# A change to a kernel

A Trainium2 kernel in Tile. Each change is traced through the code before it is run; then its result is given, and at the end why.

## The inputs

From the reference program:

~~~python
D_MODEL = 1024
BATCH = 1
SEQ = 256
DEPTH = 1
CHUNK = 64
Q_BLOCK = 128
MIX_WIDTH = D_MODEL
POOL_WIDTH = MIX_WIDTH // 2
POOL_WINDOWS = (2, 4, 8, 16)
POOL_GROUPS = len(POOL_WINDOWS)
POOL_GROUP_DIM = POOL_WIDTH // POOL_GROUPS
ATTN_WIDTH = MIX_WIDTH - POOL_WIDTH
DIFF_HEAD_DIM = 64
V_HEAD_DIM = 2 * DIFF_HEAD_DIM
N_DIFF_HEADS = ATTN_WIDTH // V_HEAD_DIM
IN_WIDTH = POOL_WIDTH + 3 * ATTN_WIDTH
D_FF = 2816
CONV_WIDTH = 3
ROPE_THETA = 10000.0
EPS = 1e-6
D_MIX = 2 * D_MODEL
SSD_WIDTH = D_MIX // 2
SSD_HEAD_DIM = 64
SSD_HEADS = SSD_WIDTH // SSD_HEAD_DIM
SSD_GROUPS = 2
SSD_STATE = 128
SSD_CONV = 4
SSD_XBC = SSD_WIDTH + 2 * SSD_GROUPS * SSD_STATE
ML_WIDTH = D_MIX - SSD_WIDTH
ML_HEADS = 8
ML_HEAD_DIM = ML_WIDTH // ML_HEADS
ML_CONV = 4
IN_COLS = (SSD_WIDTH + SSD_XBC + SSD_HEADS) + (4 * ML_WIDTH + 2 * ML_HEADS)
MOE_GROUPS = 4
EXPERTS_PER_GROUP = 8
N_EXPERTS = MOE_GROUPS * EXPERTS_PER_GROUP
TOP_K = 2
D_EXPERT = D_MODEL // 2
STAB_INIT = -1e30
def setup_inputs(seed=0):
    out = dict(first_inputs(seed))
    for name, value in second_inputs(seed + 1).items():
        if name != "x":
            out[name + "_2"] = value
    return out
def setup_inputs(seed=0):
    import zlib
    import numpy as np
    out = dict(_drawn_inputs(seed))
    spreads = {}
    factors = {'lambda_k2': 4.926,
     'conv_b': 2.695,
     'ml_conv_b_2': 3.43,
     'ml_i_bias_2': 64.0,
     'ml_norm_w_2': 12.517,
     'router_e_b_2': 24.151,
     'norm_f_w_2': 8.023,
     'lambda_q1': 3.803,
     'ssd_conv_b_2': 4.544,
     'ssd_norm_w_2': 4.34,
     'norm2_w_2': 3.085,
     'router_g_b_2': 5.183}
    for name, (base, spread) in spreads.items():
        noise = np.random.default_rng([zlib.crc32(name.encode()), seed]).standard_normal(out[name].shape)
        drawn = base * np.exp(spread * noise) if base else spread * noise
        out[name] = __import__('jax').numpy.asarray(drawn.astype(out[name].dtype))
    for name, factor in factors.items():
        out[name] = (out[name] * factor).astype(out[name].dtype)
    return out
~~~

## The kernel

This version passes the check below. Parts that the changes do not touch are left out, as marked.

~~~python
import contextlib
import math
from contextlib import ExitStack
import numpy as np
import concourse.bass as bass
import concourse.tile as tile
from concourse import mybir
F32 = mybir.dt.float32
F32R = mybir.dt.float32r
BF16 = mybir.dt.bfloat16
I32 = mybir.dt.int32
U32 = mybir.dt.uint32
# ... lines 13 to 15 left out
PSUM = bass.MemoryType.PSUM
# ... lines 17 to 20 left out
T = 256
D = 1024
KC = 8
NG = 22
LAG = 4
# ... lines 26 to 29 left out
NE = 32
CAP = 32
GR = 4
# ... lines 33 to 35 left out
HD_V = 12
# ... lines 37 to 76 left out
class Kern:
# ... lines 78 to 94 left out
    def prep_to(self, h, parts=1, between=None):
        nc = self.nc
        while self.prepped <= min(h, N_HALF - 1):
# ... lines 98 to 100 left out
            hi = self.hp.tile([128, 8, 128], F32R, tag=f"whi{i % 3}", name=f"whi{i}")
            lo = self.hp.tile([128, 8, 128], F32R, tag=f"wlo{i % 3}", name=f"wlo{i}")
# ... lines 103 to 118 left out
    def mm3(self, ps, w, j, x, start, stop):
        nc = self.nc
        hi, lo = w
        xh, xl = x
# ... lines 123 to 125 left out
    def gemm_tile(self, ps, i, xs, start=True, stop=True, first=0, between=None):
# ... lines 127 to 131 left out
    def gemm_late(self, ps, i, xs, after=None):
        hi, lo = self.weights(i, 1)
# ... lines 134 to 142 left out
        for _ in range(n):
# ... lines 144 to 150 left out
    def split(self, pool, tag, src, scale, hi_eng=None):
        nc = self.nc
        n = src.shape[-1]
        hi = pool.tile([128, n], F32R, tag=tag + "h", name=f"{tag}h{self.uid()}")
        lo = pool.tile([128, n], F32R, tag=tag + "l", name=f"{tag}l{self.uid()}")
# ... lines 156 to 158 left out
        else:
            nc.scalar.activation(hi, src, AF.Copy, scale=scale)
            nc.vector.scalar_tensor_tensor(
                lo, in0=src, scalar=scale, in1=hi.bitcast(F32), op0=ALU.mult, op1=ALU.subtract
# ... lines 163 to 203 left out
    def sq_add(self, acc, k, src, scale=None):
# ... lines 205 to 273 left out
        self.ident = self.idr.bitcast(F32)
# ... lines 275 to 315 left out
    def block1(self):
        nc, tc = self.nc, self.tc
        st = ExitStack()
        keep = st.enter_context(tc.tile_pool(name="keep", bufs=1))
        sa = ExitStack()
        bp = sa.enter_context(tc.tile_pool(name="b1", bufs=1))
        b2 = sa.enter_context(tc.tile_pool(name="b1d", bufs=2))
        pg = st.enter_context(tc.tile_pool(name="pg", bufs=2, space=PSUM))
        pt = st.enter_context(tc.tile_pool(name="pt", bufs=2, space=PSUM))
# ... lines 325 to 327 left out
        bp.tile([128, 24], F32, name="offb")
# ... lines 329 to 393 left out
        def scores(g, S):
            q, k = rot["q", g], rot["k", g]
            def step(qb, half):
                c0, L = (0, 128) if qb == 0 else (128, 256)
# ... lines 398 to 408 left out
        def softmax(g, S):
# ... lines 410 to 418 left out
            for r in range(4):
                for qb in range(2):
                    c0, L = (0, 128) if qb == 0 else (128, 256)
# ... lines 422 to 429 left out
            at = bp.tile([128, 2, 384], F32, tag="at", name=f"at{g}")
            for hh in range(2):
                for qb in range(2):
                    c0, L = (0, 128) if qb == 0 else (128, 256)
# ... lines 434 to 440 left out
        def turn(g, at):
            aT = []
            for hh in range(2):
                tp = pt.tile([128, 512], F32, tag="t", name=f"atp{g}{hh}")
                for b in range(3):
                    nc.tensor.transpose(tp[:, b * 128 : b * 128 + 128], at[:, hh, b * 128 : b * 128 + 128], self.ident)
                t = bp.tile([128, 3, 128], F32, name=f"aT{2 * g + hh}")
                nc.scalar.activation(t, tp[:, 0:384].rearrange("p (a b) -> p a b", a=3), AF.Copy)
                aT.append(t)
            return aT
# ... lines 451 to 503 left out
        S = psc.tile([128, 4, 512], F32, tag="S", name="S0")
# ... lines 505 to 508 left out
        S = psc.tile([128, 4, 512], F32, tag="S", name="S1")
# ... lines 510 to 513 left out
        for i in range(4):
            hi, lo = self.weights(HD_V + i)
            hi = hi.rearrange("p (a c) b -> p a (c b)", a=2)
            lo = lo.rearrange("p (a c) b -> p a (c b)", a=2)
            for u in range(2):
                kx = 2 * i + u
                for b in range(2):
                    sl = slice(b * 128, b * 128 + 128)
                    xh, xl = xg[kx][0][:, sl], xg[kx][1][:, sl]
# ... lines 523 to 562 left out
        def heads_out(hp, ot):
            tp = pt.tile([128, 2, T], F32, tag="t", name=f"otp{hp}")
# ... lines 565 to 607 left out
        bp = st.enter_context(tc.tile_pool(name="b1f", bufs=1))
        b2 = st.enter_context(tc.tile_pool(name="b1fd", bufs=2))
# ... lines 610 to 621 left out
        def conv(j):
# ... lines 623 to 636 left out
            sg = b2.tile([128, T], F32, tag="sg", name=f"sg{j}")
# ... lines 638 to 640 left out
            hi = bp.tile([128, T], F32R, tag="ah", name=f"ah{j}", bufs=LAG + 3)
            lo = bp.tile([128, T], F32R, tag="al", name=f"al{j}", bufs=LAG + 3)
# ... lines 643 to 696 left out
    def block2(self):
        nc, tc = self.nc, self.tc
        st = ExitStack()
        bp = st.enter_context(tc.tile_pool(name="b2", bufs=1))
        b2 = st.enter_context(tc.tile_pool(name="b2d", bufs=2))
        pg = st.enter_context(tc.tile_pool(name="pg2", bufs=2, space=PSUM))
        pt = st.enter_context(tc.tile_pool(name="pt2", bufs=2, space=PSUM))
        sm_ = ExitStack()
        pm = sm_.enter_context(tc.tile_pool(name="pm2", bufs=4, space=PSUM, side="right"))
        xh = self.xh2
# ... lines 707 to 741 left out
        def norms():
            for m in range(8):
                for i in range(2):
                    scale = self.c("g_fin", m) if i else 1.0
# ... lines 746 to 801 left out
        def v_step(ch, i):
# ... lines 803 to 805 left out
            hi, lo = self.weights(idx)
            idx += 1
            hi = hi.rearrange("p (a c) b -> p a (c b)", a=2)
            lo = lo.rearrange("p (a c) b -> p a (c b)", a=2)
# ... lines 810 to 817 left out
            if i == 3:
                for b in range(2):
                    nc.scalar.activation(
                        va[b][:, 4 * ch : 4 * ch + 4, 0:128], vps[b].rearrange("p (h d) -> p h d", h=4), AF.Copy,
                        scale=rt2[:, b : b + 1],
# ... lines 823 to 846 left out
        def gates1():
            tp = pt.tile([128, 512], F32, tag="t", name="dtT")
            for b in range(2):
                nc.tensor.transpose(tp[:, b * 32 : b * 32 + 32], dti[0:32, b * 128 : b * 128 + 128], self.ident[0:32, 0:32])
            for b in range(2):
                nc.vector.tensor_scalar(raw[:, b, :], tp[:, b * 32 : b * 32 + 32], rt2[:, b : b + 1], None, op0=ALU.mult)
            nc.vector.tensor_tensor(X[:, :, 0:16], raw[:, :, 0:16], self.c("dtb", 0, 16).unsqueeze(1).broadcast_to([128, 2, 16]), ALU.add)
            nc.vector.scalar_tensor_tensor(
                X[:, :, 16:24], in0=raw[:, :, 24:32], scalar=-1.0,
                in1=self.c("fb", 0, 8).unsqueeze(1).broadcast_to([128, 2, 8]), op0=ALU.mult, op1=ALU.subtract,
            )
            nc.vector.tensor_tensor(ig, raw[:, :, 16:24], self.c("ib", 0, 8).unsqueeze(1).broadcast_to([128, 2, 8]), ALU.add)
# ... lines 859 to 861 left out
            nc.scalar.activation(ye, Xa, AF.Exp, scale=-1.0)
# ... lines 863 to 877 left out
            nc.vector.scalar_tensor_tensor(
                V[:, :, 0:16], in0=spl[:, :, 0:16], scalar=-1.0, in1=an.unsqueeze(1).broadcast_to([128, 2, 16]),
# ... lines 880 to 882 left out
        def split_rows(p0, p1, src, scale):
            nc.scalar.activation(RH[p0:p1, :], src, AF.Copy, scale=scale)
            nc.vector.scalar_tensor_tensor(
                RL[p0:p1, :], in0=src, scalar=scale, in1=RH[p0:p1, :].bitcast(F32), op0=ALU.mult, op1=ALU.subtract
            )
        def gates2():
# ... lines 889 to 900 left out
            nc.vector.tensor_tensor(tmc, C[:, 2, 0:16], C[:, 0, 0:16], ALU.subtract)
            nc.vector.tensor_copy(F_[:, 0, :], C[:, 0, 16:24])
            nc.vector.tensor_tensor(F_[:, 1, :], C[:, 1, 16:24], C[:, 2, 16:24], ALU.add)
            nc.vector.tensor_tensor(e_s, ig, F_, ALU.subtract)
        cm_ = []
        def gates3():
            ep = pt.tile([128, 512], F32, tag="t", name="ep")
            for b in range(2):
                nc.tensor.matmul(
                    ep[32:40, b * 128 : b * 128 + 128], e_s[:, b, :], self.ident, start=True, stop=True, skip_group_check=True
                )
            er = b2.tile([128, T], F32, tag="pr", name="er")
            nc.vector.tensor_copy(er[32:40, :], ep[32:40, 0:T])
# ... lines 914 to 917 left out
        def gates4():
            cmp_ = pt.tile([128, 512], F32, tag="t", name="cmp")
            for b in range(2):
                nc.tensor.transpose(cmp_[:, b * 8 : b * 8 + 8], cm_[0][32:40, b * 128 : b * 128 + 128], self.ident[32:40, 32:40])
            nc.vector.tensor_tensor(mt, F_, cmp_[:, 0:16].rearrange("p (a b) -> p a b", a=2), ALU.add)
        def blocks(ps, lhs, rhs):
            for sb in range(2):
                o = slice(0, 256) if sb == 0 else slice(256, 384)
# ... lines 926 to 930 left out
        def states():
            for g in range(2):
# ... lines 933 to 935 left out
                nc.scalar.activation(t, ps[:, 0:384], AF.Copy)
                CB.append(t)
        xdt_ = bp.tile([128, 2, 16, 64], F32, tag="xdt", name="xdt")
        def steps(hf):
            for b in range(2):
                ps = pt.tile([128, 512], F32, tag="t", name=f"xt{b}{hf}")
                for j in range(4):
                    c = 4 * hf + j
                    nc.tensor.transpose(ps[:, j * 128 : j * 128 + 128], xbc[2 + c // 2][:, c % 2, b * 128 : b * 128 + 128], self.ident)
                nc.vector.tensor_tensor(
                    xdt_[:, b, 8 * hf : 8 * hf + 8, :], ps.rearrange("p (h d) -> p h d", h=8),
                    spl[:, b, 8 * hf : 8 * hf + 8].unsqueeze(2).broadcast_to([128, 8, 64]), ALU.mult,
# ... lines 948 to 980 left out
        def rows(ps, p0, p1, i):
            for h, r in enumerate((RH, RL)):
                nc.tensor.matmul(
                    ps[:, 0:T], self.idr[p0:p1, p0 + i : p0 + i + 1].broadcast_to([p1 - p0, 128]), r[p0:p1, :],
                    start=(h == 0), stop=(h == 1), skip_group_check=True,
                )
        def decay(name, ps0, s0, ps1, s1, off):
            ar = scratch("ar")
            for b, (p_, s_) in enumerate(((ps0, s0), (ps1, s1))):
# ... lines 990 to 997 left out
        def ssd_decay(j):
            Ws = []
            for u in range(2):
                h = 2 * j + u
                cb = pt.tile([128, 512], F32, tag="t", name=f"cbc{h}")
                rows(cb, 0, 16, h)
# ... lines 1004 to 1008 left out
        def ssd_pair(j, Ws):
            yp = pm.tile([128, 512], F32, tag="m", name=f"yp{j}")
            for b in range(2):
                for u in range(2):
                    h = 2 * j + u
                    o = slice(64 * u, 64 * u + 64)
                    r = slice(128 * b, 256)
# ... lines 1016 to 1023 left out
        def ml_weights(h):
            cb = pt.tile([128, 512], F32, tag="t", name=f"ncm{h}")
            rows(cb, 32, 40, h)
# ... lines 1027 to 1032 left out
        def ml_head(h, W):
# ... lines 1034 to 1037 left out
            nc.scalar.activation(num[:, :, h, 0:129], np_[:, :, 0:129], AF.Copy)
        gacc = [e5[:, 1536 + 256 * g : 1792 + 256 * g] for g in range(2)]
        Ws = ssd_decay(0)
        for i in range(4):
            ps = pg.tile([128, 2, T], F32, tag="g", name=f"z{i}")
            if i == 3:
                m = nc.scalar.activation(em, mt, AF.Exp, scale=-1.0)
                self.behind(m, self.silu)
            for s in range(2):
                j = 2 * i + s
                nxt = ssd_decay(j + 1) if j < 7 else ml_weights(0)
                self.gemm_tile(ps[:, s, :], idx, xh)
# ... lines 1050 to 1068 left out
        def head_norms(h0, n):
            hs = slice(h0, h0 + n)
# ... lines 1071 to 1086 left out
        def head_out(h):
            tp = pt.tile([128, 512], F32, tag="t", name=f"ht{h}")
            for b in range(2):
                nb = num[:, b, h, 0:128]
                nc.vector.tensor_scalar(nb, nb, mv[:, b, h, 0:1], rs[:, b, h : h + 1], op0=ALU.subtract, op1=ALU.mult)
                nc.tensor.transpose(tp[:, b * 128 : b * 128 + 128], nb, self.ident)
            pr = b2.tile([128, T], F32, tag="pr", name=f"pr{h}")
            nc.vector.scalar_tensor_tensor(pr, in0=so[h // 2][:, h % 2, :], scalar=1.0, in1=tp[:, 0:256], op0=ALU.add, op1=ALU.mult)
# ... lines 1095 to 1104 left out
        for i in range(4):
            ps = pg.tile([128, 2, T], F32, tag="g", name=f"o{i}")
            for s in range(2):
                h = 2 * i + s
                nxt = ml_weights(h + 1) if h < 7 else None
                self.gemm_tile(ps[:, s, :], idx, xh, between=None if nxt else lambda: ml_head(h, Ws))
# ... lines 1111 to 1114 left out
            oh = b2.tile([128, 2, T], F32, tag="u", name=f"oh{i}")
            nc.vector.tensor_tensor(oh, ps, rhb, ALU.mult)
            so.append(bp.tile([128, 2, T], F32, tag=f"xbc{2 + i}", name=f"so{i}"))
            nc.scalar.activation(so[i], oh, AF.Tanh)
# ... lines 1119 to 1135 left out
        pa = self.ctx.enter_context(tc.tile_pool(name="pacc", bufs=1, space=PSUM, side="right"))
        self.accb = [pa.tile([128, 2, T], F32, name=f"eacc{c}") for c in range(4)]
        acc = self.acc = [self.accb[c // 2][:, c % 2, :] for c in range(8)]
        idx = HD_WO2
        early = set()
        for m in range(8):
            res = []
            for r in RES[m]:
                ys = b2.tile([128, 2, T], F32R, tag="u", name=f"ysp{r}")
                nc.scalar.activation(ys[:, 0, :], x2[:, r, :], AF.Copy)
                nc.gpsimd.tensor_tensor(ys[:, 1, :], x2[:, r, :], ys[:, 0, :].bitcast(F32), ALU.subtract)
# ... lines 1147 to 1158 left out
        st.close()
        self.mix = mix
    def block3(self, st):
        nc, tc = self.nc, self.tc
        mix = self.mix
        mo = self.moe
        pt = st.enter_context(tc.tile_pool(name="pt3", bufs=2, space=PSUM))
        pr = st.enter_context(tc.tile_pool(name="pr3", bufs=1, space=PSUM))
        self.H = mo.tile([128, 2, D], F32, name="H")
        H = self.H.rearrange("p b (c two n) -> p b two c n", two=2, n=128)
# ... lines 1169 to 1175 left out
        def tail(p, xr, at=None):
# ... lines 1177 to 1179 left out
            at = p % 4 if at is None else at
            for b in range(2):
                bs = slice(b * 128, b * 128 + 128)
                nc.tensor.transpose(hp_[b][:, at * 128 : at * 128 + 128], xr[:, bs], self.ident)
            for b in range(2):
                bs = slice(b * 128, b * 128 + 128)
# ... lines 1186 to 1188 left out
        def part(i, p0, p1, at=None):
            n = p1 - p0
            cs = slice(p0 % 4, p0 % 4 + n)
            at = cs.start if at is None else at
            src = [hp_[b][:, 128 * at : 128 * (at + n)] for b in range(2)]
            for b in range(2):
                junk = self.rsm.tile([128, 512], F32, tag="x3s", name=f"x3s{i}{b}", bufs=1)
                nc.scalar.activation(junk[:, 0 : 128 * n], src[b], AF.Square, accum_out=ssq[:, b, i : i + 1])
            if i == 2:
                for b in range(2):
                    nc.scalar.activation(root[:, b : b + 1], ssq[:, b, 2:3], AF.Sqrt, scale=1.0 / D, bias=sa[:, b : b + 1])
                nc.vector.scalar_tensor_tensor(sn, in0=ssq[:, :, 2], scalar=-0.5 / D, in1=sn, op0=ALU.mult, op1=ALU.add)
            for b in range(2):
                nc.scalar.activation(H[:, b, p0 // 4, cs, :], src[b].rearrange("p (c n) -> p c n", n=128), AF.Copy)
# ... lines 1203 to 1210 left out
                part(1, 4, 7)
                nc.vector.tensor_tensor(sa, ssq[:, :, 0], ssq[:, :, 1], ALU.add)
                nc.vector.tensor_scalar(sa, sa, 1.0 / D, EPS, op0=ALU.mult, op1=ALU.add)
                nc.vector.tensor_scalar(sn, sa, -0.5, None, op0=ALU.mult)
        prev = None
        copies = []
        for p, m in enumerate(MO):
            self.gemm_tile(
                acc[m], HD_WO2 + 8 + p, mix, start=False, stop=False, first=8, between=prev and (lambda: between(*prev))
            )
            xr = self.rsm.tile([128, T], F32, tag="x3g", name=f"x3g{m}", bufs=3)
            copies.append(nc.scalar.activation(xr, acc[m], AF.Copy))
            prev = p, xr
        rp = self.ppy.tile([128, 512], F32, tag="py", name="rankp")
# ... lines 1225 to 1231 stand in the diff
        )
        self.rt3 = rt = mo.tile([128, 2], F32, name="rt3")
        self.rsqrt_root(rt, root, sn)
        sm = mo
        L = sm.tile([128, 2, 40], F32, name="L")
        for b in range(2):
            nc.vector.scalar_tensor_tensor(
                L[:, b, :], in0=rl[:, b, 0:40], scalar=rt[:, b : b + 1], in1=self.c("rb", 0, 40), op0=ALU.mult, op1=ALU.add
            )
        gm = sm.tile([128, 2, 8], F32, name="gm")
        gi = sm.tile([128, 2, 8], U32, name="gi")
        for b in range(2):
            nc.vector.max(gm[:, b, :], L[:, b, 0:8])
# ... lines 1245 to 1247 left out
        nc.vector.tensor_tensor(
            mk, self.iotau.unsqueeze(1).broadcast_to([128, 2, 4]), gi[:, :, 0:1].broadcast_to([128, 2, 4]), ALU.not_equal
        )
        me = sm.tile([128, 2, 32], F32, name="me")
        nc.vector.scalar_tensor_tensor(
            me.rearrange("p b (g e) -> p b g e", g=4), in0=mk.unsqueeze(3).broadcast_to([128, 2, 4, 8]), scalar=-BIG,
# ... lines 1254 to 1261 left out
        oh = sm.tile([128, 2, 2, 32], BF16, name="oh")
        nc.vector.tensor_tensor(
            oh.rearrange("p k b e -> p b k e"), self.eordu.unsqueeze(1).unsqueeze(1).broadcast_to([128, 2, 2, 32]),
            ti[:, :, 0:2].unsqueeze(3).broadcast_to([128, 2, 2, 32]), ALU.is_equal,
        )
        for k in range(2):
            nc.tensor.matmul(
                rp[:, 0:64], self.stri, oh[:, k].rearrange("p b e -> p (b e)"), start=(k == 0), stop=False, skip_group_check=True
            )
            nc.tensor.matmul(rp[:, 32:64], self.onesb, oh[:, k, 0, :], start=False, stop=(k == 1), skip_group_check=True)
# ... lines 1272 to 1275 left out
        nc.vector.tensor_tensor(A, oh[:, 0], oh[:, 1], ALU.add)
# ... lines 1277 to 1281 left out
        def ranks():
            o = nc.vector.scalar_tensor_tensor(rank, in0=self.place, scalar=1.0 - MARK, in1=A, op0=ALU.add, op1=ALU.mult)
            self.behind(o, self.mult)
        self.ranks, self.counts = ranks, counts
        self.cnt = mo.tile([1, 32], I32, name="cnt")
        self.masked = me
        self.routed = rt, L, gm, tv, oh
        self.fixed = {}
    def gates(self, after):
        nc, mo = self.nc, self.moe
        sm = mo
        rt, L, gm, tv, oh = self.routed
        gd = sm.tile([128, 2, 4], F32, name="gd")
        o = nc.vector.tensor_tensor(gd, L[:, :, 0:4], gm[:, :, 0:1].broadcast_to([128, 2, 4]), ALU.subtract)
        self.behind(o, after)
        ge = sm.tile([128, 2, 4], F32, name="ge")
        nc.scalar.activation(ge, gd, AF.Exp)
        pg_ = sm.tile([128, 2], F32, name="pgr")
        nc.vector.reduce_sum(pg_, ge, axis=AX.X)
        td = sm.tile([128, 2], F32, name="td")
        o = nc.vector.tensor_tensor(td, tv[:, :, 1], tv[:, :, 0], ALU.subtract)
        self.behind(o, after)
        te = sm.tile([128, 2], F32, name="te")
        nc.scalar.activation(te, td, AF.Exp)
        den = sm.tile([128, 2], F32, name="den")
        nc.vector.scalar_tensor_tensor(den, in0=te, scalar=1.0, in1=pg_, op0=ALU.add, op1=ALU.mult)
        gt = sm.tile([128, 2, 2], F32, name="gt")
        nc.vector.reciprocal(gt[:, 0, :], den)
        nc.vector.tensor_tensor(gt[:, 0, :], gt[:, 0, :], rt, ALU.mult)
        nc.vector.tensor_tensor(gt[:, 1, :], gt[:, 0, :], te, ALU.mult)
        gq = self.xh.rearrange("p c s -> p (c s)")[:, 0 : 2 * (NE + 1)].rearrange("p (b e) -> p b e", b=2)
        nc.gpsimd.tensor_copy(gq[:, :, NE], rt)
        for b in range(2):
            g = gq[:, b, 0:NE]
            nc.vector.tensor_scalar(g, oh[:, 0, b, :], gt[:, 0, b : b + 1], None, op0=ALU.mult)
            nc.vector.scalar_tensor_tensor(
                g, in0=oh[:, 1, b, :], scalar=gt[:, 1, b : b + 1], in1=g, op0=ALU.mult, op1=ALU.add
            )
        rT = self.pmi.tile([128, 512], F32, tag="mi", name="rT")
        gT = rT[:, T : 2 * T]
        for b in range(2):
            m = nc.tensor.transpose(rT[0:32, b * 128 : b * 128 + 128], self.rank[:, b, :], self.ident)
            self.behind(m, self.at)
        self.RT = mo.tile([32, T], F32R, name="RT")
        nc.scalar.activation(self.RT, rT[0:32, 0:T], AF.Copy)
        for b in range(2):
            nc.tensor.transpose(gT[0 : NE + 1, b * 128 : b * 128 + 128], gq[:, b, :], self.ident)
        self.split_gates(NE + 1, gT)
    def split_gates(self, n, src):
        nc, G = self.nc, self.GT
        nc.scalar.activation(G[0:n, :], src[0:n, 0:T], AF.Copy)
        nc.vector.tensor_tensor(G[64 : 64 + n, :], src[0:n, 0:T], G[0:n, :].bitcast(F32), ALU.subtract)
    def moe_consts(self):
        nc, mo = self.nc, self.moe
        self.rwg = self.c("rw", 0, 320).rearrange("p (c e) -> p c e", c=8)
        rwg = nc.gpsimd.tensor_tensor(
            self.rwg, self.rwg, self.c("g_n2", 0, 8).unsqueeze(2).broadcast_to([128, 8, 40]), ALU.mult
# ... lines 1339 to 1342 left out
        ir = self.ident[0 : 64 + NE + 1, :]
        nc.gpsimd.tensor_tensor(self.id2, ir[:, 0 : NE + 1], ir[:, 64 : 64 + NE + 1], ALU.add)
        it = self.rsm.tile([128, 2 * CAP], I32, name="iti")
        nc.gpsimd.iota(it, pattern=[[1, 2 * CAP]], base=0, channel_multiplier=0)
# ... lines 1347 to 1350 left out
        self.iota1 = mo.tile([128, 2 * CAP], F32, name="iota1")
        nc.gpsimd.tensor_scalar(self.iota1, it[:, 0 : 2 * CAP], 1.0, None, op0=ALU.add)
        self.iotam = mo.tile([128, CAP], F32, name="iotam")
        nc.gpsimd.tensor_scalar(self.iotam, it[:, 0:CAP], MARK, None, op0=ALU.add)
        ip = self.rsm.tile([128, 1], I32, name="ipi")
        nc.gpsimd.iota(ip, pattern=[[0, 1]], base=1, channel_multiplier=1)
        self.iotap = mo.tile([128, T // CAP], F32, name="iotap")
        nc.gpsimd.tensor_copy(self.iotap[:, 0:1], ip)
        for d in range(1, 128 // CAP):
            ps = self.iotap[CAP * d : CAP * d + CAP, 0:1]
            nc.gpsimd.tensor_scalar(ps, ps, -float(CAP * d), None, op0=ALU.add)
        for r in range(1, T // CAP):
            nc.gpsimd.tensor_scalar(self.iotap[:, r : r + 1], self.iotap[:, 0:1], float(CAP * r), None, op0=ALU.add)
# ... lines 1364 to 1377 left out
        nc.gpsimd.tensor_scalar(sf2, self.ident, MARK, None, op0=ALU.mult)
# ... lines 1379 to 1381 left out
    def eregs(self, q):
# ... lines 1383 to 1386 left out
        if q % 6 == 0 or q == NSLOT or self.ereg is None:
            cnt = nc.values_load(self.cnt[0:1, i : i + 1] if i < GR else self.ce[0:1, 0, i : i + 1], engines=[SP])
            eid = EORDER[i] if i < GR else nc.values_load(self.ce[0:1, 1, i : i + 1], engines=[SP])
            self.ereg = cnt, eid
        return self.ereg
    def eload(self, q, regs=None):
# ... lines 1393 to 1396 left out
        slot = self.eslots[q % NSLOT]
        if q < NSLOT:
            nc.sync.dma_start(slot, self.we[EORDER[i], c])
        else:
            cnt, eid = regs or self.eregs(q)
            src = self.we[eid, c] if i < GR else self.we[bass.ds(eid, 1), c].rearrange("o p n -> (o p) n")
            nc.sync.dma_start(slot, src, cond=cnt > 0, cond_hint=True)
    def compact(self):
        nc, mo = self.nc, self.moe
# ... lines 1406 to 1416 left out
        def sizes(after):
# ... lines 1418 to 1422 left out
            nc.vector.tensor_scalar(cc[:, 1:2], ne, 0.0, ec[:, 2:3], op0=ALU.is_equal, op1=ALU.mult)
        def places():
            nc.tensor.matmul(pp[0:NE, 1:2], self.stri[0:NE, 0:NE], ne, start=False, stop=True, skip_group_check=True)
            nc.vector.tensor_tensor(pos, pp[0:NE, 1:2], cc[:, 1:2], ALU.add)
            for h in range(2):
                nc.vector.tensor_scalar(
                    P2[64 * h : 64 * h + NE, :], self.iotam[0:NE, 0:NE], pos, None, op0=ALU.is_equal
# ... lines 1430 to 1434 left out
        def moved():
            pd = self.ppy.tile([128, 512], F32, tag="py", name="cmpd")
# ... lines 1437 to 1444 left out
            nc.scalar.activation(self.RT, pd[0:NE, 0:T], AF.Copy)
        def gates():
            pg = self.pmi.tile([128, 512], F32, tag="mi", name="cmpg")
            nc.tensor.matmul(pg[0:NE, 0:T], P2, gT[0 : 64 + NE, :], start=True, stop=True, skip_group_check=True)
            self.split_gates(NE, pg)
        return sizes, places, order, moved, gates
    def gtile(self, name, shape, dt):
        if name not in self.fixed:
            self.fixed[name] = self.ep.tile(shape, dt, name=name, bufs=1)
        return self.fixed[name]
    def gather(self, i0, n, r0, S, xs, sel):
        nc = self.nc
        u = self.uid()
        def select():
            rk = self.rank
            if r0:
                rk = self.gtile("rk", [128, 2, 1], F32)
                nc.vector.tensor_scalar(rk, self.rank[:, :, i0 : i0 + 1], -float(CAP * r0), None, op0=ALU.add)
            iota = self.iota1
            if first:
                rk, iota = self.place, self.iotam
            for b in range(2):
                rc = rk[:, b, 0:1] if r0 else rk[:, b, i0 : i0 + n]
                o = nc.vector.tensor_tensor(
                    sel[:, b], iota[:, 0:S].unsqueeze(1).broadcast_to([128, n, S]),
                    rc.unsqueeze(2).broadcast_to([128, n, S]), ALU.is_equal,
                )
# ... lines 1472 to 1478 stand in the diff
                    between()
                ch = slice((c0 + c) * 128, (c0 + c) * 128 + 128)
                for b in range(2):
                    m = nc.tensor.matmul(
                        ps[:, c * n * S : (c + 1) * n * S], self.H[:, b, ch], sel[:, b].rearrange("p k s -> p (k s)"),
                        start=(b == 0), stop=(b == 1), skip_group_check=True,
                    )
            src = ps[:, 0 : per * n * S].rearrange("p (c s) -> p c s", c=per)
            if c0 < 4 or not first:
                g = self.gn2[:, c0 : c0 + per].unsqueeze(2).broadcast_to([128, per, n * S])
                self.mult = nc.vector.tensor_tensor(xs[:, c0 : c0 + per, :], src, g, ALU.mult)
            else:
                for c in range(per):
                    nc.scalar.activation(xs[:, c0 + c, :], src[:, c, :], AF.Copy, scale=self.gn2[:, c0 + c : c0 + c + 1])
            return m
# ... lines 1494 to 1512 stand in the diff
        nc = self.nc
# ... lines 1514 to 1520 stand in the diff
            if hint:
# ... lines 1522 to 1563 stand in the diff
        nc.vector.tensor_scalar(self.st, bp[:, 0:T], self.iotap[:, r : r + 1], None, op0=ALU.is_equal)
        return m0, m1, m2
# ... lines 1566 to 1590 stand in the diff
        self.pmi = st.enter_context(tc.tile_pool(name="pmi", bufs=1, space=PSUM))
# ... lines 1592 to 1610 stand in the diff
        sizes(chosen)
        parts[1]()
        self.counts()
# ... lines 1614 to 1621 stand in the diff
            loads, vals = nc.values_load_multi_w_load_instructions(src, engines=list(engines))
            for ld in loads:
                for a in after:
                    self.behind(ld, a)
            return vals[0], loads
        cv = {}
        def loads(i, first, n):
            for q in range(6 * i + first, 6 * i + first + n):
                self.eload(NSLOT + q)
        def more(i, r, before=()):
# ... lines 1632 to 1644 stand in the diff
                        self.behind(m, b)
                more(i, r + 1)
        def refill(q0, regs):
# ... lines 1648 to 1658 stand in the diff
            if i == 0:
# ... lines 1660 to 1667 stand in the diff
            if i + 1 < NE:
                cv[i + 1], before = count(i + 1, marks)
            if i:
                loads(i - 1, 4, 2)
            q0 = NSLOT + 6 * i
            if i < GR:
                ahead = 4 if i else min(4, max(0, 6 * GR - q0))
                regs = [self.eregs(q) for q in range(q0, q0 + ahead)]
            with tc.If(cv[i] > CAP, label=f"over{i}_1") as c:
                more(i, 1, before)
                if i < GR:
                    refill(q0, regs)
            if i < GR:
                with c.Else():
# ... lines 1682 to 1686 left out
        def last(i):
            self.turn()
            m = self.down(i)
            root = nc.scalar.activation(self.warm[:, 0:1], self.warm[:, 1:2], AF.Sqrt)
            self.behind(root, m)
            self.factors(0, self.left)
            self.flush()
        def nest(i):
# ... lines 1695 to 1697 left out
            with tc.If(cv[i] > 0) as c:
# ... lines 1699 to 1702 left out
        for i in range(GR):
            body(i)
        nest(GR)
    def factors(self, h, after):
        nc = self.nc
        ps = self.pmi.tile([128, 512], F32, tag="mi", name=f"go{self.uid()}")
        for c in range(4):
            nc.tensor.matmul(
                ps[:, 128 * c : 128 * c + 128], self.go[:, 4 * h + c : 4 * h + c + 1].broadcast_to([128, 128]), self.ident,
                start=True, stop=True, skip_group_check=True,
            )
        g = self.H.rearrange("p b d -> p (b d)")[:, 512 * h : 512 * h + 512]
        o = nc.scalar.activation(g, ps, AF.Copy) if h else nc.vector.tensor_copy(g, ps)
        self.behind(o, after)
# ... lines 1717 to 1739 stand in the diff
        nc.vector.tensor_scalar(sn, sv, -0.5 / D, -0.5 * EPS, op0=ALU.mult, op1=ALU.add)
        self.rsqrt_root(rt, root, sn)
# ... lines 1742 to 1753 stand in the diff
    return v.reshape(-1, 128).T
def _rows(v):
    v = np.asarray(v).reshape(1, -1)
    return np.broadcast_to(v, (128, v.shape[1]))
def _mt(w, cols):
    k = w.shape[0] // 128
    return w[:, cols].reshape(k, 128, 128).transpose(1, 0, 2)
def dense_stream(w_in, w_o, w_up, w_down, w_in_2, w_out_2):
    halves = []
    for part in (512, 1024):
        for g in range(2):
            for t in range(2):
                cols = []
# ... lines 1767 to 1770 left out
    for m in range(4):
        halves.append(_mt(w_in, slice(m * 128, m * 128 + 128)))
# ... lines 1773 to 1782 left out
    for what, j in FFN:
        if what == "u":
            halves.append(_mt(w_up, slice(j * 128, j * 128 + 128)))
        elif what == "d":
# ... lines 1787 to 1791 left out
    halves.append(_mt(dt, slice(0, 128)))
    xb = [_mt(w_in_2, slice(1024 + m * 128, 1024 + m * 128 + 128)) for m in XBC]
    qk = [_mt(w_in_2, slice(2576 + m * 128, 2576 + m * 128 + 128)) for m in QKO]
# ... lines 1795 to 1800 left out
    for m in range(8):
        halves.append(_mt(w_in_2, slice(m * 128, m * 128 + 128)))
    for m in range(8):
        halves.append(_mt(w_in_2, slice(5648 + m * 128, 5648 + m * 128 + 128)))
    t = w_out_2.reshape(16, 128, 8, 128)
    for kh in range(2):
        for m in range(8) if kh == 0 else MO:
            halves.append(t[8 * kh : 8 * kh + 8, :, m, :].transpose(1, 0, 2))
# ... lines 1809 to 1812 left out
def const_pack(a):
# ... lines 1814 to 1817 left out
    ecol[:GR, 1] = 1.0
    ecol[:NE, 2] = MARK + NE - 1 - np.arange(NE)
    parts = {
# ... lines 1821 to 1843 left out
    cols = [np.asarray(parts[n], np.float32) for n in CONST_COLS]
# ... lines 1845 to 1854 left out
def emit(tc, xT, pos, cp, wd, we, out, dbg=None, stage=3, manual=False):
    with ExitStack() as ctx:
        if manual:
            ctx.enter_context(tc.manual_schedule())
        K = Kern(ctx, tc, xT, pos, cp, wd, we, out, dbg)
        K.NR = 6
        K.hst = hst = ExitStack()
        K.hp = hst.enter_context(tc.tile_pool(name="hp", bufs=1, side="right"))
        hst.enter_context(tc.tile_pool(name="off", bufs=1, side="right")).tile([128, 16], F32, name="off")
        K.xhp = hst.enter_context(tc.tile_pool(name="xhp", bufs=1, side="right"))
# ... lines 1865 to 1872 left out
        K.eslots = [K.early[i][:, 0:2048] for i in (4, 0, 1, 5, 2, 6, 3, 7, 8)]
# ... lines 1874 to 1876 left out
        K.mixp = mst.enter_context(tc.tile_pool(name="mixp", bufs=1))
# ... lines 1878 to 1880 left out
        K.moe = ctx.enter_context(tc.tile_pool(name="moe", bufs=1))
        K.rsm = hst.enter_context(tc.tile_pool(name="rsm", bufs=1, side="right"))
        r2 = ctx.enter_context(tc.tile_pool(name="ring2", bufs=1, reuse_waits="tile"))
        ring2 = [r2.tile([128, 2048], F32, name=f"ringb{i}") for i in range(R2)]
        K.eslots += [K.y.rearrange("p c t -> p (c t)")] + ring2 + [K.ring[s % K.NR] for s in range(N_DENSE - K.NR, N_DENSE)]
# ... lines 1886 to 1889 left out
        K.ppy = s4.enter_context(tc.tile_pool(name="ppy", bufs=1, space=PSUM))
# ... lines 1891 to 1893 left out
        if stage == 2:
            for c in range(4):
                tc.nc.vector.tensor_copy(K.y[:, 2 * c : 2 * c + 2, :], K.accb[c])
# ... lines 1897 to 1900 left out
        K.eslots += [ring3[i] for i in ORD3]
        for q in range(10 + R2, len(K.eslots)):
            K.eload(q)
        K.ep = ctx.enter_context(tc.tile_pool(name="ep", bufs=2, side="right"))
        K.small = ctx.enter_context(tc.tile_pool(name="small2", bufs=2, side="right"))
# ... lines 1906 to 1912 left out
NSLOT = 10 + R2 + 6 + R3
# ... lines 1914 to 1928 left out
~~~

## The check

Each version is built for the chip and then run in the instruction-level simulator with its race detector on. The run must end, and the outputs must be finite and agree with the reference within bounds. A version can fail by a data race, a semaphore race, a deadlock, NaN or inf, wrong values, a read of memory that it has not written, or a refusal by the build. The simulator fills memory that was never written with NaN and refuses most reads of bytes that still belong to an earlier tile. Tile gives a tile its slot at its first write; tiles of one tag take their slots in the order in which the code first writes them, while other ready work may be reordered; a deadlock over slots is found when the kernel is built.

## Change 1, to the kernel above

~~~diff
--- before.py
+++ after.py
@@ -1225,7 +1225,6 @@
         hp_[0], hp_[1] = rp[:, 256:384], rp[:, 384:512]
         tail(*prev, 0)
         part(2, 7, 8, 0)
-        self.sums = self.accb
         self.residual()
         self.busy(
             rp[:, 256:512].rearrange("p (a b) -> p a b", a=2), self.idr, self.idr.unsqueeze(1).broadcast_to([128, 2, 128]), BUSY
@@ -1472,7 +1471,7 @@
             return o
         first = i0 == 0 and r0 == 0
         def inputs(c0, per, between=None):
-            pool, tag = (self.pmi, "mi") if c0 == 0 else (self.pgu, "gu") if c0 < 4 else (self.ppy, "py")
+            pool, tag = (self.pmi, "mi") if c0 == 0 else (self.pgu, "gu") if first else (self.ppy, "py")
             ps = pool.tile([128, 512], F32, tag=tag, name=f"xsp{u}_{c0}")
             for c in range(per):
                 if c == per // 2 and between:
@@ -1494,19 +1493,20 @@
         cuts = ((0, 2), (2, 2), (4, 4)) if first else ((0, 4), (4, 4))
         return [select] + [lambda *between, c=c: inputs(*c, *between) for c in cuts]
     def residual(self):
-        for j in range(4):
+        self.sums = [[self.accb[2 * b + h].rearrange("p a t -> p (a t)") for h in range(2)] for b in range(2)]
+        for h in range(2):
             for b in range(2):
                 self.nc.tensor.matmul(
-                    self.sums[j][:, b, :], self.ident, self.H[:, b, 256 * j : 256 * j + 256],
-                    start=(b == 0), stop=False, skip_group_check=True,
+                    self.sums[b][h], self.ident, self.H[:, b, 512 * h : 512 * h + 512], start=True, stop=False, skip_group_check=True
                 )
     def flush(self):
-        for b in range(2):
-            for y in self.y:
-                for j in range(4):
-                    rows = slice(CAP * j, CAP * j + CAP)
+        for y in self.y:
+            for s in range(2):
+                for t in range(4):
+                    rows = slice(CAP * t, CAP * t + CAP)
+                    b = (s + t // 2) % 2
                     self.nc.tensor.matmul(
-                        self.sums[j][:, b, :], self.st[rows, b * 128 : b * 128 + 128], y[rows, :],
+                        self.sums[b][t % 2], self.st[rows, b * 128 : b * 128 + 128], y[rows, :],
                         start=False, stop=False, skip_group_check=True,
                     )
     def enter(self, i, r, xs, steps={}, hint=None, prev=None):
@@ -1514,7 +1514,7 @@
         u = self.uid()
         w = [self.eslots[(6 * i + c) % NSLOT] for c in range(4)]
         gu = self.pgu.tile([128, 512], F32, tag="gu", name=f"gu{u}")
-        sg, col = self.sg, self.col
+        z, col = self.z, self.col
         first = i == 0 and r == 0
         m0 = nc.scalar.activation(self.warm[:, 0:1], self.warm[:, 1:2], AF.Exp if first else AF.Silu)
         def ahead(o, engine):
@@ -1522,42 +1522,44 @@
                 with self.tc.issue_after(o.ins):
                     self.tc.mark_branch_hint_location(*hint, engines=[engine])
         ahead(m0, ACT_)
-        for kc in range(8):
-            for j in range(4):
-                wt = w[2 * (kc // 4) + j // 2].rearrange("p (k n) -> p k n", k=4)
+        for kc in range(4):
+            for t in range(4):
                 m1 = nc.tensor.matmul(
-                    gu[32 * j : 32 * j + 32, 0:256], xs[:, kc, :], wt[:, kc % 4, 256 * (j % 2) : 256 * (j % 2) + 256],
-                    start=(kc == 0), stop=(kc == 7), skip_group_check=True,
+                    gu[32 * t : 32 * t + 32, :], xs[:, 4 * (t // 2) + kc, :], w[t][:, 512 * kc : 512 * kc + 512],
+                    start=(kc == 0), stop=(kc == 3), skip_group_check=True,
                 )
             if kc == 0:
                 ahead(m1, PE_)
-            if kc == (6 if first else 1):
-                if prev is not None:
-                    self.turn()
+            if kc == (3 if first else 0):
                 bp = self.pmi.tile([128, 512], F32, tag="mi", name=f"rbp{u}")
                 nc.tensor.matmul(
                     bp[:, 0:T], self.idr[0:NE, i : i + 1].broadcast_to([NE, 128]), self.RT, start=True, stop=True,
                     skip_group_check=True,
                 )
-                for e, n in ((i, 128), (NE, 64)):
+                for e, n in ((i, 64), (NE, 32)):
                     nc.tensor.matmul(
                         bp[0:n, T : 2 * T], self.id2[:, e : e + 1].broadcast_to([64 + NE + 1, n]), self.GT,
                         start=True, stop=True, skip_group_check=True,
                     )
-                nc.scalar.activation(sg, bp[:, T : 2 * T], AF.Copy)
+                if prev is not None:
+                    self.turn()
+                sg = z[:, 0:256]
+                nc.scalar.activation(sg, bp[0:64, T : 2 * T], AF.Copy)
                 m = nc.vector.scalar_tensor_tensor(
-                    sg, in0=bp[:, 0:T], scalar=self.iotap[:, r : r + 1], in1=sg, op0=ALU.is_equal, op1=ALU.mult,
+                    sg, in0=bp[0:64, 0:T], scalar=self.iotap[0:64, r : r + 1], in1=sg, op0=ALU.is_equal, op1=ALU.mult,
                     accum_out=col,
                 )
                 ahead(m, DVE_)
-                if prev is not None:
-                    self.down(prev)
+            if kc == 1 and prev is not None:
+                self.down(prev)
             if kc in steps:
                 self.at = m1
                 steps[kc]()
-        nc.scalar.activation(sg[64:128, :], gu[0:64, 0:256], AF.Silu, scale=col[0:64, :])
+        nc.scalar.activation(z, gu[64:128, :], AF.Copy)
+        nc.vector.tensor_tensor(z, gu[0:64, :], z, ALU.add)
+        nc.scalar.activation(gu[32:64, :], z[0:32, :], AF.Silu, scale=col[0:32, :])
         m2 = nc.vector.scalar_tensor_tensor(
-            sg[64:128, :], in0=gu[64:128, 0:256], scalar=col[64:128, :], in1=sg[64:128, :], op0=ALU.mult, op1=ALU.mult
+            z[32:64, :], in0=z[32:64, :], scalar=col[32:64, :], in1=gu[32:64, :], op0=ALU.mult, op1=ALU.mult
         )
         if prev is not None:
             self.flush()
@@ -1566,25 +1568,23 @@
     def turn(self):
         nc = self.nc
         self.py = self.ppy.tile([128, 512], F32, tag="py", name=f"py{self.uid()}")
-        tp = self.py[:, T : T + 128]
-        for b in range(2):
-            nc.tensor.transpose(
-                tp[:, b * 64 : b * 64 + 64], self.sg[64:128, b * 128 : b * 128 + 128], self.ident[64:128, 64:128]
-            )
-        nc.scalar.activation(self.hT.rearrange("p b s -> p (b s)"), tp, AF.Copy)
+        tp = self.py[:, 0:128]
+        for q in range(4):
+            nc.tensor.transpose(tp[:, 32 * q : 32 * q + 32], self.z[32:64, 128 * q : 128 * q + 128], self.ident[32:64, 32:64])
+        nc.scalar.activation(self.hT.rearrange("p q s -> p (q s)"), tp, AF.Copy)
     def down(self, i):
         nc = self.nc
         py = self.py
-        for q in range(4):
-            wt = self.eslots[(6 * i + 4 + q // 2) % NSLOT].rearrange("p (k n) -> p k n", k=2)
-            for j in range(4):
+        for q in range(2):
+            for t in range(4):
+                wt = self.eslots[(6 * i + 4 + t // 2) % NSLOT].rearrange("p (k n) -> p k n", k=2)
                 nc.tensor.matmul(
-                    py[32 * j : 32 * j + 32, 0:256], self.hT[:, q % 2, 32 * (q // 2) : 32 * (q // 2) + 32],
-                    wt[:, q % 2, 256 * j : 256 * j + 256], start=(q == 0), stop=(q == 3), skip_group_check=True,
+                    py[32 * t : 32 * t + 32, :], self.hT[:, 2 * (t // 2) + q, :], wt[:, q, 512 * (t % 2) : 512 * (t % 2) + 512],
+                    start=(q == 0), stop=(q == 1), skip_group_check=True,
                 )
         hi, lo = self.y
-        m = nc.scalar.activation(hi, py[:, 0:256], AF.Copy)
-        self.left = nc.vector.tensor_tensor(lo, py[:, 0:256], hi.bitcast(F32), ALU.subtract)
+        m = nc.scalar.activation(hi, py, AF.Copy)
+        self.left = nc.vector.tensor_tensor(lo, py, hi.bitcast(F32), ALU.subtract)
         return m
     def experts(self, st):
         nc, tc = self.nc, self.tc
@@ -1592,19 +1592,20 @@
         self.pgu = st.enter_context(tc.tile_pool(name="pgu", bufs=2, space=PSUM))
         NS = NSLOT
         assert NS == len(self.eslots)
-        self.y = [self.ep.tile([128, 256], F32R, name=f"y{j}", bufs=1) for j in range(2)]
+        self.y = [self.ep.tile([128, 512], F32R, name=f"y{j}", bufs=1) for j in range(2)]
         self.st = self.ep.tile([128, T], F32R, name="oneh", bufs=1)
-        self.hT = self.ep.tile([128, 2, 64], F32, name="hT", bufs=1)
-        self.sg = self.ep.tile([128, 256], F32, name="esg", bufs=1)
-        self.col = self.ep.tile([128, 1], F32, name="col", bufs=1)
+        self.hT = self.ep.tile([128, 4, CAP], F32, name="hT", bufs=1)
+        self.z = self.ep.tile([64, 512], F32, name="ez", bufs=1)
+        self.col = self.ep.tile([64, 1], F32, name="col", bufs=1)
         xh = self.ep.tile([128, 8, 2 * CAP], F32, name="xh", bufs=1)
-        sel = self.ep.tile([128, 2, GR, CAP], F32, name="sel", bufs=1)
+        self.xh = xh
         selh = self.ep.tile([128, 2, 1, 2 * CAP], F32, name="selh", bufs=1)
+        sel = self.ep.tile([128, 2, 2, 2 * CAP], F32, name="sel", bufs=1)
         self.warm = self.ep.tile([1, 2], F32, name="warm", bufs=1)
         nc.gpsimd.memset(self.warm, 0.0)
         self.xs = self.ep.tile([128, 8, GR * CAP], F32, name="xs", bufs=1)
-        self.xh = xh
-        groups = [self.gather(GR * g, GR, 0, CAP, self.xs, sel) for g in range(NE // GR)]
+        groups = {0: self.gather(0, GR, 0, CAP, self.xs, sel.rearrange("p b k (h s) -> p b (k h) s", h=2))}
+        groups |= {i: self.gather(i, 2, 0, 2 * CAP, self.xs, sel) for i in range(GR, NE, 2)}
         sizes, places, order, moved, gates = self.compact()
         parts = groups[0]
         chosen = parts[0]()
@@ -1614,8 +1615,9 @@
         places()
         parts[2]()
         order()
+        parts[3]()
         routing = {
-            0: self.ranks, 1: lambda: self.gates(chosen), 3: parts[3],
+            0: self.ranks, 1: lambda: self.gates(chosen),
         }
         def count(i, after, engines=(PE_, ACT_, DVE_, SP)):
             src = self.cnt[0:1, i : i + 1] if i < GR else self.ce[0:1, 0, i : i + 1]
@@ -1632,13 +1634,17 @@
             if r * CAP >= T:
                 return
             with tc.If(cv[i] > CAP * r, label=f"over{i}_{r}") if r > 1 else contextlib.nullcontext():
-                if r % 2:
-                    for f in self.gather(i, 1, r, 2 * CAP, xh, selh):
-                        f()
-                s0 = CAP * ((r - 1) % 2)
                 n = CAP * (r + 1)
+                odd = r % 2 == (0 if i < GR else 1)
+                if r == 1 and odd:
+                    xs = self.xs[:, :, 2 * CAP * (i % 2) + CAP : 2 * CAP * (i % 2) + 2 * CAP]
+                else:
+                    if not odd:
+                        for f in self.gather(i, 1, r, 2 * CAP, xh, selh):
+                            f()
+                    xs = xh[:, :, CAP:] if odd else xh[:, :, 0:CAP]
                 marks = self.enter(
-                    i, r, xh[:, :, s0 : s0 + CAP], {}, (f"over{i}_{r + 1}", cv[i] > n) if n < T else None, i
+                    i, r, xs, {}, (f"over{i}_{r + 1}", cv[i] > n) if n < T else None, i
                 )
                 for m in marks:
                     for b in before:
@@ -1648,11 +1654,11 @@
             for q in range(4):
                 self.eload(q0 + q, regs[q] if q < len(regs) else None)
         def body(i):
-            g, k = divmod(i, GR)
-            if k == 0 and g:
-                for f in groups[g][1:]:
+            if i in groups and i:
+                for f in groups[i][1:]:
                     f()
-            xs = self.xs[:, :, CAP * k : CAP * k + CAP]
+            s0 = CAP * i if i < GR else 2 * CAP * (i % 2)
+            xs = self.xs[:, :, s0 : s0 + CAP]
             marks = self.enter(
                 i, 0, xs, {} if i else routing, (f"over{i}_1", cv[i] > CAP if i else "LikelyTaken"), i - 1 if i else None
             )
@@ -1660,8 +1666,8 @@
                 moved()
                 gates()
                 self.rank = self.rank2
-            if k == GR - 1 and i + 1 < NE:
-                groups[g + 1][0]()
+            elif i + 1 in groups:
+                groups[i + 1][0]()
             before = ()
             if i == 0:
                 cv[0], _ = count(0, ())
@@ -1717,23 +1723,21 @@
     def finish(self):
         nc = self.nc
         H = self.H.rearrange("p b d -> p (b d)")
-        junk = H[:, 1024:1280]
-        g = [H[:, 256 * j : 256 * j + 256] for j in range(4)]
+        junk = H[:, 1536:2048]
+        g = [H[:, 512 * h : 512 * h + 512] for h in range(2)]
         o = self.xs.rearrange("p (b c) s -> p b (c s)", b=2)
-        oh = [self.xh.rearrange("p c s -> p (c s)"), H[:, 1280:1792]]
-        ss = self.moe.tile([128, 2, 4], F32, name="ss4")
+        oh = [self.xh.rearrange("p c s -> p (c s)"), H[:, 1024:1536]]
+        ss = self.moe.tile([128, 2, 2], F32, name="ss4")
         sv = self.moe.tile([128, 2], F32, name="sv4")
         rt = self.moe.tile([128, 2], F32, name="rt4")
         root = self.moe.tile([128, 2], F32, name="root4")
         sn = self.moe.tile([128, 2], F32, name="sn4")
         eps = self.eps
-        for j in range(4):
-            for b in range(2):
-                nc.scalar.activation(junk, self.sums[j][:, b, :], AF.Square, accum_out=ss[:, b, j : j + 1])
-            if j < 2:
-                nc.vector.tensor_tensor(
-                    o[:, :, 256 * j : 256 * j + 256], self.sums[j], g[j].unsqueeze(1).broadcast_to([128, 2, 256]), ALU.mult
-                )
+        for h in range(2):
+            for b in range(2):
+                nc.scalar.activation(junk, self.sums[b][h], AF.Square, accum_out=ss[:, b, h : h + 1])
+                if h == 0:
+                    nc.vector.tensor_tensor(o[:, b, :], self.sums[b][0], g[0], ALU.mult)
         nc.vector.reduce_sum(sv, ss, axis=AX.X)
         rooted = nc.scalar.activation(root, sv, AF.Sqrt, scale=1.0 / D, bias=eps)
         self.factors(1, rooted)
@@ -1742,12 +1746,9 @@
         out = self.out_d.rearrange("(b p) f -> p b f", b=2)
         for b in range(2):
             r = rt[:, b : b + 1]
-            nc.scalar.activation(o[:, b, 0:512], o[:, b, 0:512], AF.Copy, scale=r)
-            nc.scalar.dma_start(out[:, b, 0:512], o[:, b, 0:512])
-            for j in range(2, 4):
-                nc.vector.scalar_tensor_tensor(
-                    oh[b][:, 256 * j - 512 : 256 * j - 256], in0=self.sums[j][:, b, :], scalar=r, in1=g[j], op0=ALU.mult, op1=ALU.mult
-                )
+            nc.scalar.activation(o[:, b, :], o[:, b, :], AF.Copy, scale=r)
+            nc.scalar.dma_start(out[:, b, 0:512], o[:, b, :])
+            nc.vector.scalar_tensor_tensor(oh[b], in0=self.sums[b][1], scalar=r, in1=g[1], op0=ALU.mult, op1=ALU.mult)
             nc.sync.dma_start(out[:, b, 512:1024], oh[b])
 def _fm(v):
     v = np.asarray(v).reshape(-1)
~~~

### Trace

1. Hunks in order.
- block3: `self.sums = self.accb` goes; `residual` now sets `sums`.
- `inputs`: for c0>0 the pool choice is `pgu`/"gu" in the first group, `ppy`/"py" otherwise.
- `residual`, `flush`: `sums[b][h]` is all of `accb[2b+h]`, 512 columns; `flush` has new loops and a new `b`.
- `enter`: 4×4 matmuls of N=512 into `gu`; new `z`, `col` on 64 partitions; Silu writes into PSUM `gu[32:64]`; `turn` and `down` move.
- `turn`, `down`: four 32-row transposes into `py[:, 0:128]`; `down` writes all of `py`.
- `experts`: `y` [128,512], `hT` [128,4,32], `z` [64,512], `sel` [128,2,2,64]; `groups` becomes a dict with pairs from expert 4.
- `routing`: `parts[3]` runs before the loop.
- `more`, `body`: new `xs` slices.
- `finish`: `o`, `g`, `junk`, `oh`, `ss` are re-indexed.

2. Does `o` in `finish` have the width its new uses need? `self.xs` stays `[128, 8, GR * CAP]` = [128, 8, 128], 1024 elements per partition. The unchanged line `o = self.xs.rearrange("p (b c) s -> p b (c s)", b=2)` gives c=4, s=128, so `o` is [128, 2, 512]. The old code wrote `o[:, :, 256*j : 256*j+256]` for j<2, which is 512 columns and agrees. So `o[:, b, :]` is [128,512], like `sums[b][0]`, `g[0]` and `out[:, b, 0:512]`. The shapes match.

3. The rest of `finish`. `g[0]` = H 0:512 and `g[1]` = H 512:1024 are what `factors(h)` writes. `oh[1]` = 1024:1536 and `junk` = 1536:2048 are disjoint from them. `xh` is 8×64 = 512 wide. `ss[:, b, h]` is written for all four (b,h) before `reduce_sum`. Nothing here is read unwritten.

4. `residual`: each `sums[b][h]` is one whole 2 KiB bank, opened by one `start=True` matmul with `H[:, b, 512h:512h+512]`. All 128 partitions and 512 columns get their bits set, so later `start=False` matmuls add.

5. Gate/up indices. The old weight for global k-chunk K and column block j was `w[2*(K//4)+j//2]`, columns `512*(K%4)+256*(j%2)`. So `w[0]`, `w[2]` hold the first 512 output columns for K 0-3 and K 4-7, and `w[1]`, `w[3]` the second 512. New: t=0 is gate with K=kc, t=1 up with K=kc, t=2 gate with K=4+kc, t=3 up with K=4+kc. `z = gu[64:128]` plus `gu[0:64]` gives gate on rows 0:32 and up on rows 32:64. Each t has its own quadrant, so `start=(kc == 0)` clears only its own bits. This agrees with the old layout.

6. Scales. Old: e=i filled 128 rows, then e=NE overwrote 0:64, so gate rows took `rt` and up rows the gate weight. New: e=i fills 64, e=NE overwrites 0:32. `iotap` repeats every CAP=32 rows, so `iotap[0:64]` fits. `col[0:32]` scales the Silu of `z[0:32]`; `col[32:64]` scales up. The final product has in0 `z[32:64]` and scalar `col[32:64]` in one quadrant and one PSUM tensor input. The add `tensor_tensor(z, gu[0:64, :], z)` has one PSUM input too. The fp32 ScalarE write into `gu[32:64]` follows the VectorE read of it on the same tile, a tracked dependency.

7. Is the previous expert's hidden state in `z[32:64]` destroyed? `self.turn()` is traced before `nc.scalar.activation(sg, bp[0:64, T : 2 * T], AF.Copy)` writes `z[:, 0:256]`, so the transposes read first and the write waits. `hT[:, q]` is hidden chunk q. `down` uses chunk `2*(t//2)+q` with slot `4+t//2`, row q, as the old chunk-to-weight map did. `down` overwrites `py[:, 0:128]` only after `hT` is copied out of it, since it reads `hT`.

8. PSUM slots. First group: c0=0 takes "mi", c0=2 and c0=4 take the two "gu" slots; `gu` of expert 0 needs the first of these released, and its reader `tensor_tensor(xs...)` precedes it in code. c0=4: 4×4×32 = 512 columns. Pair groups: per=4, n=2, S=64 gives 512 columns and xs slice [128,4,128]. `more`: 4×1×64 = 256. In the pair groups "py" for c0=4 follows `down(prev)`'s readers. No cycle shows. What `compact` takes in its omitted lines is left out.

9. Slices in `more`. i<4: r=1 is not odd and gathers ranks 33..96 into `xh`, r=2 uses `xh[:, :, CAP:]`, up to r=7. i≥4: r=1 uses the second half of the pair gather at `64*(i%2)+32`; r=2 gathers, r=3 takes the upper half. `groups[4][0]()` runs at i=3, `groups[6][0]()` at i=5; i=31 finds no key 32. `xs` is rewritten at even i after `more(i-1)`. Indices hold.

10. `flush` banks. Row tile t (operands start at partition 32t) writes bank `accb[2b + t%2]`, b=(s+t//2)%2. `y` rows t hold output half t%2, partial over hidden chunks t//2, and each t meets both b, so the sums are right.
- s=0: t0→bank 0, t1→1, t2→2, t3→3.
- s=1: t0→2, t1→3, t2→0, t3→1.
- next y, s=0: t0→0, t1→1, t2→2, t3→3.

11. Are those writes kept apart? In the old `flush`, `sums[j]` was always written from row tile j, so each bank had one row tile. Now bank 2 is written by row tile 2 (s=0) and two instructions later by row tile 0 (s=1); bank 3 by tile 3 then tile 1; bank 0 by tile 2 then tile 0 of the next `y`. All write 128 partitions, so the quadrants coincide. The Trainium skill, PSUM — Partial Sum Buffer, states that different row tiles may not access one bank at the same time, that software must synchronise them, and that two such writes raise a collision. The Trainium skill, TensorE: Matmul & The Clock Gate, states that matmuls start and end in program order but that those on distinct row groups run concurrently, a few ns apart. Tile 0 at s=1 only has to follow tile 0 at s=0, while tile 2's 512-column write to bank 2 started later and is still streaming. Tile gives two TensorE instructions queue order only, which does not cover row tiles. No wait or other engine's instruction stands between the two matmuls of the bank 2 pair or of the bank 3 pair. The two writes to bank 2 are unordered in time.

12. When is it met? `flush` runs in `enter` whenever `prev is not None`: at `body(1)` at the latest, which is unconditional. It comes after the legal first expert.

13. Space: `y` grows 2×1 KiB, `z` 1 KiB, `sel` is 1 KiB before and after; 3 KiB in all. Other pools are left out, so the total cannot be formed.

14. Weighing. Shapes, indices, written-bits and slots close, so values would be right if the writes were serial. The one open fault is the bank shared between row tiles in `flush`, present on every run. An SBUF overflow at build would come earlier but is not shown by any printed line. The forecast is a PSUM bank conflict reported as a race, with a pass as the main alternative should the two-instruction spacing be counted as sufficient.

Verdict before the run: it fails with a data race (chance of passing: 33 in 100).

### Result

The version failed with a data race.

~~~text
PsumBankConflict: PSUM bank conflict (core 0): PE WRITE(eacc2_6042) and the earlier PE WRITE(eacc2_6042) both use PSUM bank 6, partitions 0-31, and nothing orders them: the earlier instruction is PE instruction #4123 and engine PE is only synchronized with PE instructions through #4112. PSUM collision: two Tensor Engine matmuls from different row tiles (stationary operands at SBUF partitions 64 and 0, tiling mode 32x128) write the same PSUM bank quadrant (partitions 0-127 and 0-127) without ordering. The PE array runs different row tiles of one tiling mode concurrently; on trn2 this is NRT error 1004 (PSUM_COLLISION) at 4 or more fp32 columns per matmul and silently wrong sums at 1-2 columns.
Prior Instruction I-7718 :  PE Matmult out=[dt.float32@eacc2_6042_set:[[512, 128], [1, 512]]] in=[dt.float32r@y0_6917_set+32768:[[512, 32], [1, 512]], dt.float32r@oneh_6919_set+16512:[[256, 32], [1, 128]]] start_tensor_calc=False stop_tensor_calc=False tile_size=(32, 128) tile_position=(64, 0) 
Current Instruction I-7720 :  PE Matmult out=[dt.float32@eacc2_6042_set:[[512, 128], [1, 512]]] in=[dt.float32r@y0_6917_set:[[512, 32], [1, 512]], dt.float32r@oneh_6919_set+128:[[256, 32], [1, 128]]] start_tensor_calc=False stop_tensor_calc=False tile_size=(32, 128) tile_position=(0, 0) 
~~~

## Trying a fix

Step 11 found it: I-7718 is `flush` at s=0, t=2 (tile_position 64) and I-7720 is s=1, t=0 (tile_position 0), both into `eacc2`. Each bank needs one row tile, so `down` must put both hidden partials of an output half in adjacent rows.

~~~diff
--- before.py
+++ after.py
@@ -1502,10 +1502,9 @@
     def flush(self):
         for y in self.y:
-            for s in range(2):
-                for t in range(4):
-                    rows = slice(CAP * t, CAP * t + CAP)
-                    b = (s + t // 2) % 2
+            for b in range(2):
+                for h in range(2):
+                    rows = slice(64 * h, 64 * h + 64)
                     self.nc.tensor.matmul(
-                        self.sums[b][t % 2], self.st[rows, b * 128 : b * 128 + 128], y[rows, :],
+                        self.sums[b][h], self.st[rows, b * 128 : b * 128 + 128], y[rows, :],
                         start=False, stop=False, skip_group_check=True,
                     )
@@ -1578,7 +1577,7 @@
         for q in range(2):
             for t in range(4):
-                wt = self.eslots[(6 * i + 4 + t // 2) % NSLOT].rearrange("p (k n) -> p k n", k=2)
+                wt = self.eslots[(6 * i + 4 + t % 2) % NSLOT].rearrange("p (k n) -> p k n", k=2)
                 nc.tensor.matmul(
-                    py[32 * t : 32 * t + 32, :], self.hT[:, 2 * (t // 2) + q, :], wt[:, q, 512 * (t % 2) : 512 * (t % 2) + 512],
+                    py[32 * t : 32 * t + 32, :], self.hT[:, 2 * (t % 2) + q, :], wt[:, q, 512 * (t // 2) : 512 * (t // 2) + 512],
                     start=(q == 0), stop=(q == 1), skip_group_check=True,
                 )
~~~

`py` rows 0:64 now hold output half 0 and rows 64:128 half 1. `st` repeats its one-hot rows every 32, so a 64-row matmul sums both hidden partials. Row tile 0 writes only banks 0 and 2 of `accb`, row tile 64 only 1 and 3. Space and slots stay as they were. The risk is a later fault, in values or in the overflow branches, that this early stop hid; a pass is the likelier outcome. Chance of passing: 85 in 100.

The patched version passed the check.

By the patched code each bank gets its `flush` writes from one 64-row tile, and the pass shows no conflict on the paths that were run and values that agree within bounds; the patched version was not run on a chip. The patch cures the fault. It gives up four 32-row tiles for two, with 8 matmuls a `flush` instead of 16. "`down` must put" is too strong: a wait between the two tiles would also do. "Row tile 0 writes only banks 0 and 2" holds for `flush`; `residual` writes all four from all 128 rows.

## Why change 1 failed

The rule that decides the case comes from the message and from the Trainium skill, PSUM — Partial Sum Buffer: different row tiles of one tiling mode may not write one bank quadrant without synchronisation, and queue order on the Tensor Engine does not supply it. Before the change, `flush` was safe because it wrote `sums[j]` from row tile j alone.

On a chip (not run), both sources give error 1004, PSUM_COLLISION, for writes of 512 columns.

The trace in hindsight. The forecast was right. Steps 10 and 11 decided it. Step 13 holds as a count of growth per partition: the two `y` tiles add 1 KiB each, `z` takes 2 KiB against 1 KiB for `esg`, and `sel`, `col` and `hT` keep their bytes per partition, so the net is 3 KiB. The result settles step 14's doubts: the build had space, and the spacing does not order the writes. Step 8 set aside the left-out lines of `compact`. The later pairs on banks 3, 0 and 1 are gone in the patched version too.

To carry over. When a change re-maps which PSUM bank a small-K matmul writes, list for each bank the start partitions of the operands that write it. Writes from two different row tiles of one tiling mode to one bank quadrant, with only queue order between them, can collide.
